# A change to a kernel

A Trainium2 kernel in raw Bass. Each change is traced through the code before it is run; then its result is given, and at the end why.

## The inputs

From the reference program:

~~~python
D_MODEL = 1024
BATCH = 1
SEQ = 256
DEPTH = 1
GRID_W = 64
CTX_LEN = 256
HGRN_HEADS = 8
HGRN_EXPAND = 128
HGRN_DIM = HGRN_HEADS * HGRN_EXPAND
HGRN_HEAD_V = HGRN_DIM // HGRN_HEADS
CONV_DIM = D_MODEL
CONV_WIDTH = 31
FFN_DIM = 2816
N_MOD = 9
IN_COLS = 5 * HGRN_DIM + 2 * CONV_DIM
EPS = 1e-6
kernel_name = "hybrid_hgrn2_conformer_dit_block"
_drawn_inputs = setup_inputs
def setup_inputs(seed: int = 0) -> dict:
    key = jax.random.key(seed)
    ks = jax.random.split(key, 32)
    nrm = lambda k, shape, s: jax.random.normal(k, shape, jnp.float32) * s
    D, L = D_MODEL, DEPTH
    lb_base = jnp.linspace(-1.0, 1.0, L + 1, dtype=jnp.float32)[:, None, None]
    return {
        "x": nrm(ks[0], (BATCH, SEQ, D), 1.0),
        "c": nrm(ks[1], (BATCH, D), 1.0),
        "ctx": nrm(ks[2], (BATCH, CTX_LEN, D), 1.0),
        "c_ctx": nrm(ks[3], (D,), 1.0),
        "w_ada": nrm(ks[4], (L, D, N_MOD * D), D ** -0.5),
        "b_ada": nrm(ks[5], (L, N_MOD * D), 0.02),
        "norm_ffn1": 1.0 + nrm(ks[6], (L, D), 0.05),
        "w_ffn1_up": nrm(ks[7], (L, D, 2 * FFN_DIM), D ** -0.5),
        "w_ffn1_down": nrm(ks[8], (L, FFN_DIM, D), FFN_DIM ** -0.5),
        "norm_mix": 1.0 + nrm(ks[9], (L, D), 0.05),
        "w_in": nrm(ks[10], (L, D, IN_COLS), D ** -0.5),
        "lb_logits": lb_base + nrm(ks[11], (L + 1, 2, HGRN_DIM), 0.1),
        "hgrn_norm": 1.0 + nrm(ks[12], (L, HGRN_HEAD_V), 0.05),
        "w_dw": nrm(ks[13], (L, CONV_WIDTH, CONV_DIM), CONV_WIDTH ** -0.5),
        "b_dw": nrm(ks[14], (L, CONV_DIM), 0.02),
        "conv_ln_g": 1.0 + nrm(ks[15], (L, CONV_DIM), 0.05),
        "conv_ln_b": nrm(ks[16], (L, CONV_DIM), 0.02),
        "w_proj_a": nrm(ks[17], (L, HGRN_DIM, D), HGRN_DIM ** -0.5),
        "w_proj_b": nrm(ks[18], (L, CONV_DIM, D), CONV_DIM ** -0.5),
        "w_gate": nrm(ks[19], (L, D, 2 * D), D ** -0.5),
        "b_gate": nrm(ks[20], (L, 2 * D), 0.02),
        "w_o": nrm(ks[21], (L, D, D), D ** -0.5),
        "norm_ffn2": 1.0 + nrm(ks[22], (L, D), 0.05),
        "w_ffn2_up": nrm(ks[23], (L, D, 2 * FFN_DIM), D ** -0.5),
        "w_ffn2_down": nrm(ks[24], (L, FFN_DIM, D), FFN_DIM ** -0.5),
        "final_norm": 1.0 + nrm(ks[25], (D,), 0.05),
    }
def setup_inputs(seed=0):
    import zlib
    import numpy as np
    out = dict(_drawn_inputs(seed))
    spreads = {}
    factors = {'ctx': 8.0,
     'c_ctx': 8.0,
     'norm_mix': 2.928,
     'hgrn_norm': 4.674,
     'b_dw': 8.0,
     'conv_ln_g': 16.849,
     'conv_ln_b': 42.33,
     'b_gate': 8.0,
     'norm_ffn2': 3.007}
    for name, (base, spread) in spreads.items():
        noise = np.random.default_rng([zlib.crc32(name.encode()), seed]).standard_normal(out[name].shape)
        drawn = base * np.exp(spread * noise) if base else spread * noise
        out[name] = __import__('jax').numpy.asarray(drawn.astype(out[name].dtype))
    for name, factor in factors.items():
        out[name] = (out[name] * factor).astype(out[name].dtype)
    return out
~~~

## The kernel

This version passes the check below. Parts that the changes do not touch are left out, as marked.

~~~python
from contextlib import ExitStack
import numpy as np
import concourse.bass as bass
from concourse import mybir
F32 = mybir.dt.float32
F32R = mybir.dt.float32r
U8 = mybir.dt.uint8
ACT = mybir.ActivationFunctionType
ALU = mybir.AluOpType
AX = mybir.AxisListType
P = 128
D = 1024
KC = D // P
T = 256
F = 2816
FC = F // P
# ... lines 17 to 20 left out
ADA = 72
EPS = 1e-6
HG = 4
SUMS = (0, 1, 3, 4)
V_N1, V_NM, V_N2, V_NF = 0, 8, 16, 24
# ... lines 26 to 53 stand in the diff
SPLIT_POOL = (VV, QQ)
def layer(nc, d):
    with ExitStack() as ctx:
        def sem(name):
            return ctx.enter_context(nc.semaphore(name))
        base = (nc.sbuf_base + 31) // 32 * 32
        slab = ctx.enter_context(nc.sbuf_tensor("slab", [P, (nc.sbuf_usable_end - base) // 4 - 16], F32))
        def at(name, shape, offset, dt=F32):
            return nc.alloc_sbuf_tensor_at(name, [P, *shape], dt, offset=base + offset)
        KB = 1024
        h = at("h", [2, KC, T], 0)
        uh = at("uh", [2, KC, T], 16 * KB, F32R)
        ul = at("ul", [2, KC, T], 32 * KB, F32R)
        raw = at("raw", [4, 8, P], 48 * KB)
# ... lines 68 to 73 stand in the diff
        act2_h = at("act2_h", [FC, T], M, F32R)
        act2_l = at("act2_l", [FC, T], M + 22 * KB, F32R)
        q = at("q", [HEADS, T], M)
        khat = at("khat", [2, HG, T], M)
        kdec = at("kdec", [2, HEADS, T], M + 8 * KB)
# ... lines 79 to 99 left out
        hb = at("hb", [KC, T], 0)
        yb = at("yb", [KC, T], 0)
        ga = at("ga", [KC, T], M + 56 * KB)
        ta = at("ta", [2, 512], M + 96 * KB)
# ... lines 104 to 109 stand in the diff
        vecs = at("vecs", [V_END], S0)
        wdw = at("wdw", [TAPS, KC], S0 + 736)
        masks = at("masks", [7, P], S0 + 736, U8)
        mod = at("mod", [ADA, 2], S0 + 1760)
# ... lines 114 to 126 stand in the diff
        ident_in, masks_in, masks_made = sem("ident_in"), sem("masks_in"), sem("masks_made")
        out_sent = sem("out_sent")
# ... lines 129 to 143 stand in the diff
        uf_made, uh_made, ul_made = sem("uf_made"), sem("uh_made"), sem("ul_made")
        out_made = sem("out_made")
        conv_step = sem("conv_step")
        z_step = sem("z_step")
# ... lines 148 to 165 left out
        def lo_wait(eng, n, i=0, per=0):
            a, b = SPLIT_POOL
            if n < a:
                eng.wait_ge(lo_dve, n + 1 + per * i)
            elif n < b:
                eng.wait_ge(lo_pool, n + 1 - a + per * i)
            else:
                eng.wait_ge(lo_dve, n + 1 - (b - a) + per * i)
# ... lines 174 to 211 left out
        def _(sp):
            def load(n, src, k=8, i=0, per=0, shape=None):
                if n >= 4:
                    lo_wait(sp, n - 4, i, per)
                dst = raw[:, n % 4, 0:k]
# ... lines 217 to 237 stand in the diff
                load(GLU + 2 * c + 1, w_in[48 + c])
            for j in range(8):
                load(VV + j, d["w_v"][j // 4, j % 4], 8, shape=2)
            sp.dma_start(ident[:], d["ident"]).then_inc(ident_in, 16)
            sp.dma_start(masks_f[:], d["masks"]).then_inc(masks_in, 16)
# ... lines 243 to 253 left out
            for c in range(KC):
                load(PA + c, d["proj_a"][c])
            for c in range(KC):
                load(WO + c, d["w_o"][c])
# ... lines 258 to 264 stand in the diff
                sp.dma_start(d["out"][c], h[:, 1, c]).then_inc(out_sent, 16)
            sp.wait_ge(out_sent, 16 * KC)
        @block.scalar
        def _(act):
            def hi(n, k=8, i=0, per=0):
                act.wait_ge(raw_in[n % 4], 16 * (n // 4 + 1) + 4 * per * i)
                if n >= 4:
                    act.wait_ge(unit_done, n - 3 + per * i)
                nc.scalar.activation(wh[:, n % 4, 0:k], raw[:, n % 4, 0:k], ACT.Copy).then_inc(hi_made, 1)
            def func(g, dst, src, f, i=0, per=0, unit=0, uper=0, sig=act_made, **kw):
                act.wait_ge(unit_done, unit + 1 + uper * i)
                if g >= 2:
                    act.wait_ge(bank_read, g - 1 + per * i)
                nc.scalar.activation(dst, src, f, **kw).then_inc(sig, 1)
            def square(which, halves, c):
# ... lines 280 to 283 left out
                src = h[:, halves, c]
                dst = ta[:, c % 2, 2 * T - w:2 * T].rearrange("p (a t) -> p a t", t=T)
                nc.scalar.activation(dst, src, ACT.Square).then_inc(sq_made, 1)
            def root(which, a, b, bk=7):
                act.wait_ge(stat_made, which + 1)
                nc.scalar.activation(rstd[:, a:b], ps[:, bk, a:b], ACT.Sqrt, scale=1.0 / D,
                                     bias=eps[:]).then_inc(rms_made, 1)
            def u_hi(which, halves, c):
                act.wait_ge(uf_made, 8 * which + c + 1)
                w = T * (halves.stop - halves.start)
# ... lines 294 to 325 stand in the diff
                ks = ahead(units, after)
# ... lines 327 to 336 stand in the diff
            root(2, 0, T, 5)
            for c in range(KC):
                hi(GLU + 2 * c + 2)
                hi(GLU + 2 * c + 3)
# ... lines 341 to 343 left out
            for c in range(2):
                for j in range(4):
                    hi(VV + 4 * c + j + 2)
                act.wait_ge(unit_done, VV + 4 * c + 4)
# ... lines 348 to 354 left out
            def state_copy(j):
                act.wait_ge(state_ps, j + 1)
                nc.scalar.activation(state[:, j], ps[:, 5, 0:2 * P].rearrange("p (a e) -> p a e", a=2), ACT.Copy,
                                     scale=-1.0).then_inc(state_made, 1)
            for j in range(8):
# ... lines 360 to 365 left out
                nc.scalar.activation(tb[:, j % 2], ps[:, 4], ACT.Copy).then_inc(turned_read, 1)
# ... lines 367 to 371 left out
                if j == 6:
                    act.wait_ge(ln_ps, 2)
                    nc.scalar.activation(rstd[:, T:2 * T], ps[:, 7, 0:T], ACT.Sqrt, scale=1.0 / D,
                                         bias=eps[:]).then_inc(ln_act, 1)
# ... lines 376 to 397 left out
            def z_act(c):
# ... lines 399 to 401 left out
                nc.scalar.activation(tb[:, c % 2, 0:T], hb[:, c], ACT.Sigmoid, scale=vecs[:, V_LNG + c:V_LNG + c + 1],
                                     bias=vecs[:, V_LNB + c:V_LNB + c + 1]).then_inc(zs_made, 1)
# ... lines 404 to 411 left out
            for j in range(8):
                hi(GA + j + 2)
                g = G_GA + j
                func(g, ta[:, j % 2, 0:T], ps[:, bank(g), 0:T], ACT.Sigmoid, unit=GA + j,
                     bias=vecs[:, V_BGATE + j:V_BGATE + j + 1])
# ... lines 417 to 424 left out
            def o_root(b):
# ... lines 426 to 428 left out
                nc.scalar.activation(orms[:].rearrange("p (a h) t -> p a (h t)", a=2),
                                     ps[:, 6 - 2 * b:8 - 2 * b], ACT.Sqrt, scale=1.0 / P,
                                     bias=eps[:]).then_inc(orms_made, 1)
            def o_hi(b):
                act.wait_ge(of_made, b + 1)
                nc.scalar.activation(ozh[:, HG * b:HG * b + HG], onorm[:], ACT.Copy).then_inc(ozh_made, 1)
            tasks = {2: [(o_square, 0)], 3: [(o_root, 0)], 4: [(o_hi, 0), (o_square, 1)], 5: [(o_root, 1)],
                     6: [(o_hi, 1)]}
            for c in range(KC):
# ... lines 438 to 440 left out
                func(g, ta[:, c % 2, 0:T], ps[:, bank(g), 0:T], ACT.Sigmoid, unit=PB + 2 * c + 1,
                     bias=vecs[:, V_BGATE + 8 + c:V_BGATE + 9 + c])
# ... lines 443 to 446 left out
            for c in range(KC):
                hi(PA + c + 2)
                act.wait_ge(yf_made, c + 1)
                nc.scalar.activation(yh[:, c], tb[:, c % 2, 0:T], ACT.Copy).then_inc(yh_made, 1)
            nc.scalar.preload_act_table(ACT.Sqrt)
            for c in range(KC):
                hi(WO + c + 2)
                act.wait_ge(bank_read, G_WO + c + 1)
                square(3, lat, c)
            root(3, T, 2 * T)
            for c in range(KC):
# ... lines 458 to 472 stand in the diff
            nc.gpsimd.memset(dec[:, 1, :, 0:1], 1.0).then_inc(ready, 1)
            for n in range(*SPLIT_POOL):
                pool.wait_ge(hi_made, n + 1)
                nc.gpsimd.tensor_tensor(wl[:, n % 4], raw[:, n % 4], wh[:, n % 4].bitcast(F32),
                                        ALU.subtract).then_inc(lo_pool, 1)
# ... lines 478 to 481 left out
            for level in range(1, 8):
                m = 1 << (level - 1)
                for gr in range(2):
# ... lines 485 to 493 left out
                    nc.gpsimd.tensor_tensor(x, x, tk, ALU.mult).then_inc(k_up[gr], 1)
                    even, odd, dst = tot_halves(gr, m)
                    nc.gpsimd.tensor_tensor(dst, even, odd, ALU.mult).then_inc(tot_up[gr], 1)
        @block.vector
        def _(dve):
            links = [0]
            def link(ins):
                links[0] += 1
                ins.then_inc(chain, 1)
                dve.wait_ge(chain, links[0])
            def lo(n, k=8, i=0, per=0):
                dve.wait_ge(hi_made, n + 1 + per * i)
                nc.vector.tensor_tensor(wl[:, n % 4, 0:k], raw[:, n % 4, 0:k], wh[:, n % 4, 0:k].bitcast(F32),
# ... lines 507 to 532 stand in the diff
                dve.wait_ge(sq_made, n + 1)
                if c:
                    dve.wait_ge(ssq_made, n)
                    nc.vector.tensor_tensor(ssq[:, a:b], ssq[:, a:b], ta[:, c % 2, a:b], ALU.add).then_inc(ssq_made, 1)
                else:
                    nc.vector.tensor_copy(ssq[:, a:b], ta[:, 0, a:b]).then_inc(ssq_made, 1)
            def invert(which, a, b):
                dve.wait_ge(rms_made, which + 1)
                nc.vector.reciprocal(rstd[:, a:b], rstd[:, a:b]).then_inc(rstd_made, 1)
                dve.wait_ge(rstd_made, which + 1)
# ... lines 543 to 546 left out
            def u_lo(which, halves, c):
                w = T * (halves.stop - halves.start)
                dve.wait_ge(uh_made, 8 * which + c + 1)
                nc.vector.tensor_tensor(ul[:, halves, c], tb[:, c % 2, 2 * T - w:2 * T].rearrange(
                    "p (a t) -> p a t", t=T), uh[:, halves, c].bitcast(F32), ALU.subtract).then_inc(ul_made, 1)
            def normed(which, s, c, sc, shift):
                n = 8 * which + c
                nc.vector.tensor_tensor(ta[:, c % 2, T:2 * T], h[:, s, c], rstd[:, s * T:s * T + T],
                                        ALU.mult).then_inc(t_made, 1)
# ... lines 556 to 573 stand in the diff
                if c < KC:
                    if c >= 2:
                        dve.wait_ge(ul_made, c - 1)
                    affine(0, c, 0, t_first[:, 0, c], 0, 0)
# ... lines 578 to 589 stand in the diff
                                            ALU.mult).then_inc(bank_read, 1)
                    dve.wait_ge(bank_read, g + 1 + 2 * i)
                    j = js + j0 + s
                    at_j = j0 + s + 2 * i
                    hj = ah[:, bass.ds(at_j, 1)] if per else ah[:, at_j:at_j + 1]
                    lj = al[:, bass.ds(at_j, 1)] if per else al[:, at_j:at_j + 1]
                    f = tb[:, s, 0:w].unsqueeze(1)
# ... lines 597 to 608 stand in the diff
                units = list(units)
                w = T * (halves.stop - halves.start)
                ks = ahead(units, after)
# ... lines 612 to 624 stand in the diff
                                                       ALU.mult, ALU.add)
# ... lines 626 to 642 stand in the diff
                if c < 7:
                    lo(GLU + 2 * c + 2)
                    lo(GLU + 2 * c + 3)
                normed(2, 0, c, 1, 3)
                g = G_GLU + c
                dve.wait_ge(act_made, acts(g))
                nc.vector.tensor_tensor(glu[:, c, PAD:PAD + T], ps[:, bank(g), 0:T], ta[:, c % 2, 0:T],
                                        ALU.mult).then_inc(bank_read, 1)
# ... lines 651 to 653 left out
            def convolve(count):
                for _ in range(count):
# ... lines 656 to 658 left out
                    src = glu[:, c, tap:tap + T]
# ... lines 660 to 675 left out
            for j in range(16):
# ... lines 677 to 682 left out
                nc.vector.tensor_scalar(f, ta[:, j % 2, 0:T], oml, lb, ALU.mult, ALU.add).then_inc(z_step, 1)
                fl = tot1[gr][:, 1 - way, hl]
                nc.vector.tensor_scalar(fl, ta[:, j % 2, T:2 * T], oml, lb, ALU.mult, ALU.add).then_inc(bank_read, 1)
                dve.wait_ge(z_step, 3 * j + 1)
                if way == 0:
                    dst, src = dec[:, 0, j % 2, T - 2::-1], f[:, T - 1:0:-1]
                else:
                    dst, src = dec[:, 1, j % 2, 1:T], f[:, 0:T - 1]
                nc.vector.tensor_tensor_scan(dst, src, src, 1.0, ALU.mult, ALU.bypass).then_inc(z_step, 1)
# ... lines 692 to 784 left out
            for j in range(8):
# ... lines 786 to 788 left out
                nc.vector.tensor_copy(ga[:, j], ta[:, j % 2, 0:T]).then_inc(bank_read, 1)
                scan_step()
                z_dve(j)
            def o_dve(b):
# ... lines 793 to 797 left out
                nc.vector.scalar_tensor_tensor(onorm[:], onorm[:], col(V_HN), gout[:, HG * b:HG * b + HG],
                                               ALU.mult, ALU.mult).then_inc(of_made, 1)
            def o_lo(b):
                dve.wait_ge(ozh_made, b + 1)
                nc.vector.tensor_tensor(ozl[:, HG * b:HG * b + HG], onorm[:],
                                        ozh[:, HG * b:HG * b + HG].bitcast(F32), ALU.subtract).then_inc(ozl_made, 1)
            tasks = {3: (o_dve, 0), 4: (o_lo, 0), 5: (o_dve, 1), 6: (o_lo, 1)}
            for c in range(KC):
# ... lines 806 to 809 left out
                nc.vector.tensor_tensor(yb[:, c], ps[:, bank(g) + 1, 0:T], ta[:, c % 2, 0:T], ALU.mult).then_inc(bank_read, 1)
# ... lines 811 to 815 left out
            for c in range(KC):
                lo(PA + c + 2)
                g = G_PA + c
                dve.wait_ge(unit_done, PA + c + 1)
                nc.vector.tensor_tensor(tb[:, c % 2, 0:T], ps[:, bank(g), 0:T], ga[:, c], ALU.mult).then_inc(bank_read, 1)
                dve.wait_ge(bank_read, g + 1)
                nc.vector.tensor_tensor(tb[:, c % 2, 0:T], tb[:, c % 2, 0:T], yb[:, c], ALU.add).then_inc(yf_made, 1)
                dve.wait_ge(yh_made, c + 1)
                nc.vector.tensor_tensor(yl[:, c], tb[:, c % 2, 0:T], yh[:, c].bitcast(F32),
                                        ALU.subtract).then_inc(yl_made, 1)
            for c in range(KC):
                lo(WO + c + 2)
                g = G_WO + c
                dve.wait_ge(unit_done, WO + c + 1)
                nc.vector.scalar_tensor_tensor(h[:, 1, c], ps[:, bank(g), 0:T], mod[:, 40 + c, 1:2], h[:, 1, c],
                                               ALU.mult, ALU.add).then_inc(bank_read, 1)
# ... lines 832 to 834 left out
            invert(3, T, 2 * T)
            for c in range(KC + 1):
                if c < KC:
                    normed(3, 1, c, 2, 6)
# ... lines 839 to 846 stand in the diff
                                               ALU.mult, ALU.mult).then_inc(out_made, 1)
        @block.tensor
        def _(pe):
            def three(out, w_hi, w_lo, x_hi, x_lo, start, stop):
# ... lines 851 to 853 left out
            def unit(n, out, xs, k0=0, k=8, start=True, stop=True, i=0, per=0, need=None):
                lo_wait(pe, n, i, per)
                for j in range(k):
                    if need is not None:
                        pe.wait_ge(ul_made, need + j + 1)
                    x = three(out, wh[:, n % 4, j], wl[:, n % 4, j], *xs(k0 + j),
                              start=start and j == 0, stop=stop and j == k - 1)
                x.then_inc(unit_done, 1)
            def free(g, i=0, per=0):
                if g >= 2:
                    pe.wait_ge(bank_read, g - 1 + per * i)
            def out512(b):
# ... lines 866 to 915 stand in the diff
                g = G_GLU + c
                free(g)
                unit(GLU + 2 * c, ps[:, bank(g), 0:T], u_lat, need=8 if c == 0 else None)
                unit(GLU + 2 * c + 1, ps[:, bank(g) + 1, 0:T], u_lat)
            pe.wait_ge(ul_made, 24)
            for c in range(2):
                pe.wait_ge(bank_read, G_GLU if c == 0 else G_V)
                for j in range(4):
                    n = VV + 4 * c + j
                    lo_wait(pe, n)
# ... lines 926 to 934 left out
                    x.then_inc(unit_done, 1)
# ... lines 936 to 1053 left out
            for c in range(KC):
                g = G_WO + c
                free(g)
                if c == 0:
                    pe.wait_ge(yl_made, 8)
                unit(WO + c, ps[:, bank(g), 0:T], lambda k: (yh[:, k], yl[:, k]))
# ... lines 1060 to 1067 stand in the diff
    k, n = w.shape
    return np.ascontiguousarray(w.reshape(k // P, P, n // P, P).transpose(2, 1, 0, 3))
def _columns(x):
    return x.reshape(-1, P).T
def kernel(**inputs):
# ... lines 1073 to 1088 left out
    arrays = {
        "x": tokens(a["x"][0]),
        "ctx": tokens(a["ctx"][0]),
        "cvec": np.stack([_columns(a["c_ctx"]), _columns(a["c"][0])], axis=2),
        "vecs": np.concatenate(
            [_columns(a[n].reshape(-1)) for n in ("norm_ffn1", "norm_mix", "norm_ffn2", "final_norm", "b_ada",
                                                  "b_gate", "lb_logits", "hgrn_norm", "b_dw", "conv_ln_g",
                                                  "conv_ln_b")], axis=1),
# ... lines 1097 to 1103 stand in the diff
        "w_v": w_in[:, 3 * D:4 * D].reshape(4, 2, P, 2, 512).transpose(3, 0, 2, 1, 4),
        "gate": _units(a["w_gate"][0]),
        "proj_a": _units(a["w_proj_a"][0]),
        "proj_b": _units(a["w_proj_b"][0]),
        "w_o": _units(a["w_o"][0]),
# ... lines 1109 to 1118 left out
~~~

## The check

Each version is built for the chip and then run in the instruction-level simulator with its race detector on. The run must end, and the outputs must be finite and agree with the reference within bounds. A version can fail by a data race, a semaphore race, a deadlock, NaN or inf, wrong values, a read of memory that it has not written, or a refusal by the build. The simulator fills memory that was never written with NaN and refuses most reads of bytes that still belong to an earlier tile.

## Change 1, to the kernel above

~~~diff
--- before.py
+++ after.py
@@ -26,28 +26,22 @@
 V_BADA, V_BGATE, V_LB, V_HN = 32, 104, 120, 152
 V_BDW, V_LNG, V_LNB, V_END = 153, 161, 169, 177
 UP1, DOWN1, GLU, VV, ZZ, QQ, GO, GA, PB, PA, WO, UP2, DOWN2, UNITS = (
-    16, 104, 140, 156, 164, 180, 188, 196, 204, 220, 228, 236, 280, 304)
+    0, 44, 68, 84, 92, 108, 116, 124, 132, 148, 156, 164, 208, 232)
 (G_UP1, G_DOWN1, G_GLU, G_V, G_Z, G_Q, G_GO, G_GA, G_PB, G_PA, G_WO, G_UP2, G_DOWN2) = (
     0, 22, 30, 38, 40, 56, 64, 72, 80, 88, 96, 104, 126)
 DOWN_K = (8, 8, 6)
 ADA_FIRST = 16
 ADA_UP = 44
-def down1_units():
-    a = ADA_FIRST + ADA_UP
+ADA_BOTH = 24
+def down_units():
     for c in range(KC):
         k0 = 0
         for k in DOWN_K:
             yield c, k0, k
             k0 += k
-        for _ in range(2 if c % 2 else 1):
-            yield None, a, KC
-            a += 1
-def down2_units():
-    for c in range(KC):
-        k0 = 0
-        for k in DOWN_K:
-            yield c, k0, k
-            k0 += k
+def ada_beside(c):
+    a = ADA_FIRST + ADA_UP + c + c // 2
+    return range(a, a + 1 + c % 2)
 def ahead(units, after):
     ks = [k for _, _, k in units] + after
     return ks[2:len(units) + 2]
@@ -68,6 +62,9 @@
         wh = at("wh", [4, 8, P], 64 * KB, F32R)
         wl = at("wl", [4, 8, P], 80 * KB, F32R)
         M = 96 * KB
+        cb = at("cb", [2, D], M + 16 * KB)
+        ada0 = at("ada0", [ADA_FIRST, KC, P], M + 24 * KB)
+        ada_raw = at("ada_raw", [2, D], M + 88 * KB)
         t_first = at("t_first", [2, KC, T], M)
         act_h = at("act_h", [FC, 2, T], M, F32R)
         act_l = at("act_l", [FC, 2, T], M + 44 * KB, F32R)
@@ -104,6 +101,7 @@
         tb = at("tb", [2, 512], M + 100 * KB)
         ssq = at("ssq", [512], M + 104 * KB)
         rstd = at("rstd", [512], M + 106 * KB)
+        junk = at("junk", [D], M + 104 * KB)
         tot4 = at("tot4", [2, 2, HG, T // 4], M + 104 * KB)
         osq = at("osq", [HG, T], M + 104 * KB)
         S0 = M + 108 * KB
@@ -114,13 +112,13 @@
         ones = at("ones", [P], S0 + 2336)
         cvec = at("cvec", [KC, 2], S0 + 2848)
         csil = at("csil", [KC, 2], S0 + 2912)
-        cc = at("cc", [KC, 2, 2], S0 + 3712, F32R)
+        dots = at("dots", [12, 2], S0 + 3712)
         scale = at("scale", [3, KC, 2], S0 + 2976)
         half_gate = at("half_gate", [2, KC, 2], S0 + 3168)
         lbt = at("lbt", [6, 16], S0 + 3296)
         eps = at("eps", [1], S0 + 3680)
         ps = ctx.enter_context(nc.psum_tensor("ps", [P, 8, 512], F32))
-        dummy = slab
+        csil_all = ps[:, 4:8].rearrange("p (x k) n -> p x (k n)", x=2)
         raw_in = [sem(f"raw_in{i}") for i in range(4)]
         small_in = sem("small_in")
         x_in = sem("x_in")
@@ -129,15 +127,20 @@
         hi_made = sem("hi_made")
         lo_dve, lo_pool = sem("lo_dve"), sem("lo_pool")
         unit_done = sem("unit_done")
-        ada_done = sem("ada_done")
+        cvec_in = sem("cvec_in")
+        ada0_in = [sem(f"ada0_in{a}") for a in range(ADA_FIRST // 2)]
+        ada_in = [sem("ada_in0"), sem("ada_in1")]
+        ada0_done = sem("ada0_done")
+        dot_both, dot_made = sem("dot_both"), sem("dot_made")
+        dots_read = sem("dots_read")
+        cb_in, csil_ps = sem("cb_in"), sem("csil_ps")
         bank_read = sem("bank_read")
         act_made = sem("act_made")
         acth_made, actl_made = sem("acth_made"), sem("actl_made")
         ready = sem("ready")
-        csil_made, cc_hi, cc_lo = sem("csil_made"), sem("cc_hi"), sem("cc_lo")
+        csil_made = sem("csil_made")
         exp_made = sem("exp_made")
         chain = sem("chain")
-        mod_made = sem("mod_made")
         sq_made, ssq_made = sem("sq_made"), sem("ssq_made")
         stat_made, rms_made, rstd_made = sem("stat_made"), sem("rms_made"), sem("rstd_made")
         t_made, tf_made = sem("t_made"), sem("tf_made")
@@ -217,21 +220,46 @@
                 if shape:
                     dst = dst.rearrange("p k c -> p (k c)").rearrange("p (a b) -> p a b", a=shape)
                 sp.dma_start(dst, src).then_inc(raw_in[n % 4], 16)
-            sp.dma_start(cvec[:], d["cvec"]).then_inc(small_in, 16)
+            def load_first(a):
+                sp.dma_start(ada0[:, a:a + 2], d["ada0"][:, a:a + 2]).then_inc(ada0_in[a // 2], 16)
+            sp.dma_start(cvec[:], d["cvec"]).then_inc(cvec_in, 16)
+            load_first(0)
+            load_first(2)
+            sp.dma_start(h[:, 0], d["ctx"]).then_inc(x_in, 16)
+            load_first(4)
+            sp.dma_start(h[:, 1], d["x"]).then_inc(x_in, 16)
+            for a in range(6, ADA_FIRST, 2):
+                load_first(a)
             sp.dma_start(vecs[:], d["vecs"]).then_inc(small_in, 16)
             sp.dma_start(wdw[:], d["wdw"]).then_inc(small_in, 16)
-            sp.dma_start(h[:, 0], d["ctx"]).then_inc(x_in, 16)
-            sp.dma_start(h[:, 1], d["x"]).then_inc(x_in, 16)
-            for a in range(ADA_FIRST):
-                load(a, d["ada"][a])
+            for s in range(4):
+                load(UP1 + s, d["up1"][s])
+            c_rows = bass.AP(d["c_rows"].tensor, d["c_rows"].offset, [[0, P], [1, 2 * D]])
+            sp.dma_start(cb[:].rearrange("p x n -> p (x n)"), c_rows).then_inc(cb_in, 16)
+            def load_ada(a, src, i=0, per=0):
+                if a >= 2:
+                    sp.wait_ge(dot_made, a - 1 + per * i)
+                elif a == 0:
+                    sp.wait_ge(uh_made, KC)
+                sp.dma_start(ada_raw[:, a % 2], src).then_inc(ada_in[a % 2], 16)
             def one(t, at):
                 return t[bass.ds(at, 1)].rearrange("o p k c -> (o p) k c")
-            with sp.Fori(0, 11) as i:
-                for s in range(4):
-                    load(UP1 + 2 * s, one(d["up1"], 4 * i + s), i=i, per=8)
-                    load(UP1 + 2 * s + 1, one(d["ada"], 4 * i + (ADA_FIRST + s)), i=i, per=8)
-            for n, (c, k0, k) in enumerate(down1_units(), DOWN1):
-                load(n, d["ada"][k0] if c is None else d["down1"][c, :, k0:k0 + k], k)
+            for a in range(2):
+                load_ada(a, d["ada"][a])
+            with sp.Fori(0, 10) as i:
+                for s in (0, 2):
+                    for e in (s, s + 1):
+                        load(UP1 + 4 + e, one(d["up1"], 4 * i + (4 + e)), i=i, per=4)
+                    for e in (s, s + 1):
+                        load_ada(2 + e, d["ada"][bass.ds(4 * i + (2 + e), 1)].rearrange("o p n -> (o p) n"), i, 4)
+            for a in (ADA_UP - 2, ADA_UP - 1):
+                load_ada(a, d["ada"][a])
+            for n, (c, k0, k) in enumerate(down_units(), DOWN1):
+                load(n, d["down1"][c, :, k0:k0 + k], k)
+                if k0 + k == FC:
+                    last = ada_beside(c).start - ADA_FIRST + 2
+                    for a in range(ada_beside(c - 1).start - ADA_FIRST + 2 if c else ADA_UP, last):
+                        load_ada(a, d["ada"][a])
             w_in = d["w_in"]
             for c in range(KC):
                 load(GLU + 2 * c, w_in[40 + c])
@@ -258,7 +286,7 @@
             with sp.Fori(0, 11) as i:
                 for s in range(4):
                     load(UP2 + s, one(d["up2"], 4 * i + s), i=i, per=4)
-            for n, (c, k0, k) in enumerate(down2_units(), DOWN2):
+            for n, (c, k0, k) in enumerate(down_units(), DOWN2):
                 load(n, d["down2"][c, :, k0:k0 + k], k)
             for c in range(KC):
                 sp.wait_ge(out_made, c + 1)
@@ -294,32 +322,33 @@
                 nc.scalar.activation(uh[:, halves, c], tb[:, c % 2, 2 * T - w:2 * T].rearrange(
                     "p (a t) -> p a t", t=T), ACT.Copy).then_inc(uh_made, 1)
             both, con, lat = slice(0, 2), slice(0, 1), slice(1, 2)
-            act.wait_ge(small_in, 48)
-            act.wait_ge(chain, 2)
-            nc.scalar.activation(lbt[:, 1:3], lbt[:, 1:3], ACT.Exp).then_inc(exp_made, 1)
+            nc.scalar.preload_act_table(ACT.Silu)
+            act.wait_ge(cvec_in, 16)
             nc.scalar.activation(csil[:], cvec[:], ACT.Silu).then_inc(csil_made, 1)
-            act.wait_ge(csil_made, 1)
-            nc.scalar.activation(cc[:, :, 0], csil[:], ACT.Copy).then_inc(cc_hi, 1)
             nc.scalar.preload_act_table(ACT.Sqrt)
             act.wait_ge(ready, 2)
             act.wait_ge(x_in, 32)
             for c in range(KC):
                 square(0, both, c)
-                hi(c)
-            root(0, 0, 2 * T)
-            for c in range(KC, ADA_FIRST + 2):
-                hi(c)
+            root(0, 0, 2 * T, 1)
+            act.wait_ge(chain, 2)
+            nc.scalar.activation(lbt[:, 1:3], lbt[:, 1:3], ACT.Exp).then_inc(exp_made, 1)
+            hi(UP1)
+            hi(UP1 + 1)
+            nc.scalar.preload_act_table(ACT.Silu)
             for c in range(KC):
                 u_hi(0, both, c)
-            nc.scalar.preload_act_table(ACT.Silu)
-            def up_body(first, g0, i, per, w, stride):
+            act.wait_ge(cb_in, 16)
+            for x in range(2):
+                nc.scalar.activation(csil_all[:, x], cb[:, x], ACT.Silu).then_inc(csil_ps, 1)
+            def up_body(first, g0, i, per, w):
                 for s in range(2):
-                    for e in range(2 * stride):
-                        hi(first + 2 * stride * s + e + 2, i=i, per=per)
-                    func(g0 + s, ta[:, s, 0:w], ps[:, 2 * s, 0:w], ACT.Silu, i, 2, first + stride * (2 * s + 1), per)
-            up_body(UP1, G_UP1, 0, 0, 512, 2)
+                    for e in range(2):
+                        hi(first + 2 * s + e + 2, i=i, per=per)
+                    func(g0 + s, ta[:, s, 0:w], ps[:, 2 * s, 0:w], ACT.Silu, i, 2, first + 2 * s + 1, per)
+            up_body(UP1, G_UP1, 0, 0, 512)
             with act.Fori(0, 10) as i:
-                up_body(UP1 + 8, G_UP1 + 2, i, 8, 512, 2)
+                up_body(UP1 + 4, G_UP1 + 2, i, 4, 512)
             nc.scalar.preload_act_table(ACT.Sqrt)
             def down_body(first, units, after, g0, which, halves):
                 units = list(units)
@@ -327,10 +356,10 @@
                 for e, (c, k0, k) in enumerate(units):
                     if e < len(ks):
                         hi(first + e + 2, ks[e])
-                    if c is not None and k0 + k == FC:
+                    if k0 + k == FC:
                         act.wait_ge(bank_read, g0 + c + 1)
                         square(which, halves, c)
-            down_body(DOWN1, down1_units(), [8, 8], G_DOWN1, 1, both)
+            down_body(DOWN1, down_units(), [8, 8], G_DOWN1, 1, both)
             root(1, T, 2 * T)
             for c in range(KC):
                 u_hi(1, lat, c)
@@ -458,15 +487,16 @@
                 u_hi(3, lat, c)
             nc.scalar.preload_act_table(ACT.Silu)
             with act.Fori(0, 11) as i:
-                up_body(UP2, G_UP2, i, 4, T, 1)
+                up_body(UP2, G_UP2, i, 4, T)
             nc.scalar.preload_act_table(ACT.Sqrt)
-            down_body(DOWN2, down2_units(), [], G_DOWN2, 4, lat)
+            down_body(DOWN2, down_units(), [], G_DOWN2, 4, lat)
             root(4, T, 2 * T)
         @block.gpsimd
         def _(pool):
             nc.gpsimd.memset(ones[:], 1.0).then_inc(ready, 1)
             nc.gpsimd.memset(eps[:], EPS).then_inc(ready, 1)
             pool.wait_ge(unit_done, GLU)
+            pool.wait_ge(dot_made, ADA - ADA_FIRST)
             nc.gpsimd.memset(glu[:, :, 0:PAD], 0.0)
             nc.gpsimd.memset(glu[:, :, PAD + T:GLUW], 0.0).then_inc(ready, 1)
             nc.gpsimd.memset(dec[:, 0, :, T - 1:T], 1.0)
@@ -507,26 +537,37 @@
                                         ALU.subtract).then_inc(lo_dve, 1)
             def col(o):
                 return vecs[:, o:o + 1]
-            dve.wait_ge(small_in, 48)
-            l0, l1 = vecs[:, V_LB:V_LB + 16], vecs[:, V_LB + 16:V_LB + 32]
-            link(nc.vector.tensor_tensor(lbt[:, 0], l0, l1, ALU.max))
-            nc.vector.tensor_tensor(lbt[:, 1], l0, lbt[:, 0], ALU.subtract)
-            link(nc.vector.tensor_tensor(lbt[:, 2], l1, lbt[:, 0], ALU.subtract))
-            dve.wait_ge(exp_made, 1)
-            link(nc.vector.tensor_tensor(lbt[:, 3], lbt[:, 1], lbt[:, 2], ALU.add))
-            link(nc.vector.reciprocal(lbt[:, 0], lbt[:, 3]))
-            link(nc.vector.tensor_tensor(lbt[:, 4], lbt[:, 1], lbt[:, 0], ALU.mult))
-            link(nc.vector.tensor_scalar(lbt[:, 5], lbt[:, 4], -1.0, 1.0, ALU.mult, ALU.add))
-            def modulation(a, b, bk):
-                src = ps[:, bk, 0:4 * (b - a)].rearrange("p (a x t) -> p a x t", x=2, t=2)
-                bias = vecs[:, V_BADA + a:V_BADA + b].unsqueeze(2).to_broadcast([P, b - a, 2])
-                link(nc.vector.tensor_tensor(mod[:, a:b], src[:, :, 0], bias, ALU.add))
-                link(nc.vector.tensor_tensor(mod[:, a:b], src[:, :, 1], mod[:, a:b], ALU.add))
-            def gain(which, m, norm):
-                g = vecs[:, norm:norm + 8].unsqueeze(2).to_broadcast([P, KC, 2])
-                link(nc.vector.scalar_tensor_tensor(scale[:, which], mod[:, 8 * m:8 * m + 8], 1.0, g, ALU.add, ALU.mult))
-            def half(which, m):
-                link(nc.vector.tensor_scalar(half_gate[:, which], mod[:, 8 * m:8 * m + 8], 0.5, None, ALU.mult))
+            def gain(which, m, norm, w=0):
+                g = vecs[:, norm:norm + 8].unsqueeze(2).to_broadcast([P, KC, 2 - w])
+                link(nc.vector.scalar_tensor_tensor(scale[:, which, :, w:2], mod[:, 8 * m:8 * m + 8, w:2], 1.0, g,
+                                                    ALU.add, ALU.mult))
+            def half(which, m, w=0):
+                link(nc.vector.tensor_scalar(half_gate[:, which, :, w:2], mod[:, 8 * m:8 * m + 8, w:2], 0.5, None,
+                                             ALU.mult))
+            def dot(a, slot, ways, i=0, per=0):
+                dve.wait_ge(ada_in[a % 2], 16 * (a // 2 + 1) + 8 * per * i)
+                if a:
+                    dve.wait_ge(dot_made, a + per * i)
+                src = ada_raw[:, a % 2]
+                if ways == 2:
+                    nc.vector.tensor_tensor_reduce(out=junk[:], in0=src, in1=csil_all[:, 0], scale=1.0, scalar=0.0,
+                                                   op0=ALU.mult, op1=ALU.add,
+                                                   accum_out=dots[:, slot, 0:1]).then_inc(dot_both, 1)
+                    dve.wait_ge(dot_both, a + 1 + per * i)
+                nc.vector.tensor_tensor_reduce(out=src, in0=src, in1=csil_all[:, 1], scale=1.0, scalar=0.0,
+                                               op0=ALU.mult, op1=ALU.add,
+                                               accum_out=dots[:, slot, 1:2]).then_inc(dot_made, 1)
+            def add_bias(a, n, ways, i=0, per=0, k=0):
+                dve.wait_ge(dot_made, a + n + per * i)
+                if per:
+                    to = mod[:, bass.ds(per * i + (ADA_FIRST + a), n), 2 - ways:2]
+                    bias = vecs[:, bass.ds(per * i + (V_BADA + ADA_FIRST + a), n)]
+                else:
+                    to = mod[:, ADA_FIRST + a:ADA_FIRST + a + n, 2 - ways:2]
+                    bias = vecs[:, V_BADA + ADA_FIRST + a:V_BADA + ADA_FIRST + a + n]
+                nc.vector.tensor_tensor(to, dots[:, 0:n, 2 - ways:2], bias.unsqueeze(2).to_broadcast([P, n, ways]),
+                                        ALU.add).then_inc(dots_read, 1)
+                dve.wait_ge(dots_read, k + 1 + i)
             def add_squares(which, w, c):
                 n = 8 * SUMS.index(which) + c
                 a, b = 2 * T - w, 2 * T
@@ -556,18 +597,28 @@
                 dve.wait_ge(t_made, n - 8 + 1)
                 affine(which, c, s, ta[:, c % 2, T:2 * T], sc, shift).then_inc(uf_made, 1)
             both, con, lat = slice(0, 2), slice(0, 1), slice(1, 2)
-            dve.wait_ge(cc_hi, 1)
-            nc.vector.tensor_tensor(cc[:, :, 1], csil[:], cc[:, :, 0].bitcast(F32), ALU.subtract).then_inc(cc_lo, 1)
             for c in range(KC):
                 add_squares(0, 2 * T, c)
-                lo(c)
             invert(0, 0, 2 * T)
             for c in range(KC):
                 nc.vector.tensor_tensor(t_first[:, :, c], h[:, :, c], rstd[:].rearrange("p (a t) -> p a t", t=T),
                                         ALU.mult).then_inc(tf_made, 1)
-                lo(KC + c)
-            dve.wait_ge(unit_done, ADA_FIRST)
-            modulation(0, ADA_FIRST, 4)
+            dve.wait_ge(small_in, 32)
+            l0, l1 = vecs[:, V_LB:V_LB + 16], vecs[:, V_LB + 16:V_LB + 32]
+            link(nc.vector.tensor_tensor(lbt[:, 0], l0, l1, ALU.max))
+            nc.vector.tensor_tensor(lbt[:, 1], l0, lbt[:, 0], ALU.subtract)
+            link(nc.vector.tensor_tensor(lbt[:, 2], l1, lbt[:, 0], ALU.subtract))
+            lo(UP1)
+            lo(UP1 + 1)
+            dve.wait_ge(exp_made, 1)
+            link(nc.vector.tensor_tensor(lbt[:, 3], lbt[:, 1], lbt[:, 2], ALU.add))
+            link(nc.vector.reciprocal(lbt[:, 0], lbt[:, 3]))
+            link(nc.vector.tensor_tensor(lbt[:, 4], lbt[:, 1], lbt[:, 0], ALU.mult))
+            link(nc.vector.tensor_scalar(lbt[:, 5], lbt[:, 4], -1.0, 1.0, ALU.mult, ALU.add))
+            dve.wait_ge(ada0_done, ADA_FIRST)
+            bias = vecs[:, V_BADA:V_BADA + ADA_FIRST].unsqueeze(2).to_broadcast([P, ADA_FIRST, 2])
+            link(nc.vector.tensor_tensor(mod[:, 0:ADA_FIRST], ps[:, 0, 0:2 * ADA_FIRST].rearrange(
+                "p (a t) -> p a t", t=2), bias, ALU.add))
             gain(0, 1, V_N1)
             dve.wait_ge(tf_made, KC)
             for c in range(KC + 1):
@@ -578,12 +629,10 @@
                     affine(0, c, 1, t_first[:, 1, c], 0, 0).then_inc(uf_made, 1)
                 if c:
                     u_lo(0, both, c - 1)
-                if c in (1, 2):
-                    lo(UP1 + c - 1)
-            def up_body(first, g0, j0, i, per, w, ah, al, js, stride):
+            def up_body(first, g0, j0, i, per, w, ah, al, js, after=None):
                 for s in range(2):
-                    for e in range(2 * stride):
-                        lo(first + 2 * stride * s + e + 2, i=i, per=per)
+                    for e in range(2):
+                        lo(first + 2 * s + e + 2, i=i, per=per)
                     g = g0 + s
                     dve.wait_ge(act_made, acts(g) + 2 * i)
                     nc.vector.tensor_tensor(tb[:, s, 0:w], ta[:, s, 0:w], ps[:, 2 * s + 1, 0:w],
@@ -597,12 +646,22 @@
                     nc.vector.tensor_copy(hj, f).then_inc(acth_made, 1)
                     dve.wait_ge(acth_made, j + 1 + 2 * i)
                     nc.vector.tensor_tensor(lj, f, hj.bitcast(F32), ALU.subtract).then_inc(actl_made, 1)
+                    if after:
+                        after(s)
             ah, al = (x[:].rearrange("p f a t -> p f (a t)") for x in (act_h, act_l))
-            up_body(UP1, G_UP1, 0, 0, 0, 512, ah, al, 0, 2)
-            with dve.Fori(0, 10) as i:
-                up_body(UP1 + 8, G_UP1 + 2, 2, i, 8, 512, ah, al, 0, 2)
-            dve.wait_ge(unit_done, DOWN1)
-            modulation(ADA_FIRST, ADA_FIRST + ADA_UP, 5)
+            def dots_beside(a, k, ways, i=0, per=0):
+                def after(s):
+                    dot(a + 2 * s, 2 * s, ways, i, per)
+                    dot(a + 2 * s + 1, 2 * s + 1, ways, i, per)
+                    if s:
+                        add_bias(a, 4, ways, i, per, k)
+                return after
+            dve.wait_ge(csil_ps, 2)
+            up_body(UP1, G_UP1, 0, 0, 0, 512, ah, al, 0, dots_beside(0, 0, 2))
+            with dve.Fori(0, 5) as i:
+                up_body(UP1 + 4, G_UP1 + 2, 2, i, 4, 512, ah, al, 0, dots_beside(4, 1, 2, i, 4))
+            with dve.Fori(0, 5) as i:
+                up_body(UP1 + 24, G_UP1 + 12, 12, i, 4, 512, ah, al, 0, dots_beside(24, 6, 1, i, 4))
             half(0, 2)
             gain(1, 4, V_NM)
             def down_body(first, units, after, g0, gates, which, halves):
@@ -612,13 +671,15 @@
                 for e in range(len(units)):
                     if e < len(ks):
                         lo(first + e + 2, ks[e])
-                    down_epilogue(first, units, e, g0, gates, which, halves, w)
+                    c, k0, k = units[e]
+                    if k0 + k == FC:
+                        down_epilogue(c, first + e, g0, gates, which, halves, w)
+                        if g0 == G_DOWN1:
+                            for a in ada_beside(c):
+                                dot(a - ADA_FIRST, a - ADA_FIRST - ADA_UP, 1)
                 add_squares(which, w, KC - 1)
-            def down_epilogue(first, units, e, g0, gates, which, halves, w):
-                c, k0, k = units[e]
-                if c is None or k0 + k < FC:
-                    return
-                dve.wait_ge(unit_done, first + e + 1)
+            def down_epilogue(c, n, g0, gates, which, halves, w):
+                dve.wait_ge(unit_done, n + 1)
                 for j, s in enumerate(range(halves.start, halves.stop)):
                     x = nc.vector.scalar_tensor_tensor(h[:, s, c], ps[:, bank(g0 + c), j * T:j * T + T],
                                                        half_gate[:, gates, c, s:s + 1], h[:, s, c],
@@ -626,17 +687,16 @@
                 x.then_inc(bank_read, 1)
                 if c:
                     add_squares(which, w, c - 1)
-            down_body(DOWN1, down1_units(), [8, 8], G_DOWN1, 0, 1, both)
+            down_body(DOWN1, down_units(), [8, 8], G_DOWN1, 0, 1, both)
             invert(1, T, 2 * T)
             for c in range(KC + 1):
                 if c < KC:
                     normed(1, 1, c, 1, 3)
                 if c:
                     u_lo(1, lat, c - 1)
-            dve.wait_ge(unit_done, GLU)
-            modulation(ADA_FIRST + ADA_UP, ADA, 6)
-            gain(2, 7, V_N2)
-            half(1, 8)
+            add_bias(ADA_UP, ADA - ADA_FIRST - ADA_UP, 1, k=11)
+            gain(2, 7, V_N2, 1)
+            half(1, 8, 1)
             invert(2, 0, T)
             dve.wait_ge(ready, 4)
             for c in range(KC):
@@ -839,8 +899,8 @@
                 if c:
                     u_lo(3, lat, c - 1)
             with dve.Fori(0, 11) as i:
-                up_body(UP2, G_UP2, 0, i, 4, T, act2_h, act2_l, 22, 1)
-            down_body(DOWN2, down2_units(), [], G_DOWN2, 1, 4, lat)
+                up_body(UP2, G_UP2, 0, i, 4, T, act2_h, act2_l, 22)
+            down_body(DOWN2, down_units(), [], G_DOWN2, 1, 4, lat)
             invert(4, T, 2 * T)
             for c in range(KC):
                 nc.vector.scalar_tensor_tensor(h[:, 1, c], h[:, 1, c], col(V_NF + c), rstd[:, T:2 * T],
@@ -866,50 +926,40 @@
                 return ps[:, b].rearrange("p (a t) -> p a t", a=2)
             u_both = lambda k: (uh[:, :, k], ul[:, :, k])
             u_lat = lambda k: (uh[:, 1, k], ul[:, 1, k])
-            def ada(n, bk, col, i=0, per=0):
-                lo_wait(pe, n, i, per)
-                def cols(w):
-                    return ps[:, bk, bass.ds(col + 2 * per * i, w)] if per else ps[:, bk, col:col + w]
-                for k in range(KC):
-                    nc.tensor.matmul(cols(4), wh[:, n % 4, k], cc[:, k].rearrange("p x t -> p (x t)"),
-                                     start=(k == 0), stop=False)
-                    x = nc.tensor.matmul(cols(2), wl[:, n % 4, k], cc[:, k, 0], start=False, stop=(k == KC - 1))
-                x.then_inc(unit_done, 1)
             def statistics(which, a, b, bk=7):
                 if which != 2:
                     pe.wait_ge(ssq_made, 8 * SUMS.index(which) + 8)
                 nc.tensor.matmul(ps[:, bk, a:b], ones[:], ssq[:, a:b], start=True, stop=True).then_inc(stat_made, 1)
-            pe.wait_ge(cc_lo, 1)
+            pe.wait_ge(csil_made, 1)
             pe.wait_ge(ready, 1)
             for a in range(ADA_FIRST):
-                if a == 6:
-                    statistics(0, 0, 2 * T)
-                ada(a, 4, 4 * a)
-            def up_body(first, g0, i, per, w, stride, xs, need=None):
+                if a == 11:
+                    statistics(0, 0, 2 * T, 1)
+                pe.wait_ge(ada0_in[a // 2], 16)
+                for k in range(KC):
+                    x = nc.tensor.matmul(ps[:, 0, 2 * a:2 * a + 2], ada0[:, a, k], csil[:, k], start=(k == 0),
+                                         stop=(k == KC - 1))
+                x.then_inc(ada0_done, 1)
+            def up_body(first, g0, i, per, w, xs, need=None):
                 for s in range(2):
                     g = g0 + s
                     free(g, i, 2)
                     for e in range(2):
                         b = 2 * s + e
-                        n = first + stride * b
-                        unit(n, out512(b) if w == 512 else ps[:, b, 0:w], xs, i=i, per=per,
+                        unit(first + b, out512(b) if w == 512 else ps[:, b, 0:w], xs, i=i, per=per,
                              need=need if b == 0 else None)
-                        if stride == 2:
-                            ada(n + 1, 5, 2 * (n - UP1), i, per)
-            up_body(UP1, G_UP1, 0, 0, 512, 2, u_both, need=0)
+            up_body(UP1, G_UP1, 0, 0, 512, u_both, need=0)
             with pe.Fori(0, 10) as i:
-                up_body(UP1 + 8, G_UP1 + 2, i, 8, 512, 2, u_both)
+                up_body(UP1 + 4, G_UP1 + 2, i, 4, 512, u_both)
             def down_body(first, units, g0, js, xs, view):
                 for n, (c, k0, k) in enumerate(units, first):
-                    if c is None:
-                        ada(n, 6, 4 * (k0 - ADA_FIRST - ADA_UP))
-                        continue
                     if k0 == 0:
                         free(g0 + c)
                     if c == 0:
                         pe.wait_ge(actl_made, js + k0 + k)
                     unit(n, view(bank(g0 + c)), xs, k0, k, start=(k0 == 0), stop=(k0 + k == FC))
-            down_body(DOWN1, down1_units(), G_DOWN1, 0, lambda k: (act_h[:, k], act_l[:, k]), out512)
+            down_body(DOWN1, down_units(), G_DOWN1, 0, lambda k: (act_h[:, k], act_l[:, k]), out512)
+            pe.wait_ge(dot_made, ADA - ADA_FIRST)
             statistics(1, T, 2 * T)
             statistics(2, 0, T, 5)
             for c in range(KC):
@@ -1060,8 +1110,8 @@
             statistics(3, T, 2 * T)
             pe.wait_ge(ul_made, 32)
             with pe.Fori(0, 11) as i:
-                up_body(UP2, G_UP2, i, 4, T, 1, u_lat)
-            down_body(DOWN2, down2_units(), G_DOWN2, 22, lambda k: (act2_h[:, k], act2_l[:, k]),
+                up_body(UP2, G_UP2, i, 4, T, u_lat)
+            down_body(DOWN2, down_units(), G_DOWN2, 22, lambda k: (act2_h[:, k], act2_l[:, k]),
                       lambda b: ps[:, b, 0:T])
             statistics(4, T, 2 * T)
 def _units(w):
@@ -1097,7 +1147,9 @@
         "wdw": a["w_dw"][0].reshape(TAPS, KC, P).transpose(2, 0, 1),
         "masks": masks,
         "ident": np.eye(P, dtype=np.float32),
-        "ada": _units(a["w_ada"][0]),
+        "c_rows": np.stack([a["c_ctx"], a["c"][0]]),
+        "ada0": _units(a["w_ada"][0][:, :ADA_FIRST * P]).transpose(1, 0, 2, 3),
+        "ada": a["w_ada"][0][:, ADA_FIRST * P:].T.reshape(ADA - ADA_FIRST, P, D),
         "up1": pairs(a["w_ffn1_up"][0]),
         "down1": _units(a["w_ffn1_down"][0]),
         "w_in": _units(w_in),
~~~

### Trace

1. Hunks in order.
- Constants: 72 ADA units leave the unit stream, so UP1=0, DOWN1=44, GLU=68, UNITS=232. `down_units` and `ada_beside` replace the two generators.
- Buffers: `cb`, `ada0`, `ada_raw` and `junk` are new; `dots` replaces `cc`; `csil_all` views PSUM banks 4-7.
- Semaphores: `cvec_in`, `ada0_in`, `ada_in`, `ada0_done`, `dot_both`, `dot_made`, `dots_read`, `cb_in`, `csil_ps` added; `ada_done`, `cc_hi`, `cc_lo`, `mod_made` removed.
- SP: new load order, `c_rows` broadcast, `load_ada` between weight loads.
- Scalar: Silu of `cb` into PSUM; Exp moved; statistics 0 in bank 1.
- Pool: one more wait. Vector: `dot`, `add_bias`, and columns limited by `w`.
- Tensor: 16 fp32 units into bank 0, later ones dropped; waits `dot_made` 56.
- Host: `c_rows`, `ada0`, transposed `ada`.

2. Unit renumbering. The shift is 72, a multiple of 4, so the n%4 slots stay aligned. In the UP1 loop, `load(UP1 + 4 + e, ..., per=4)` and `hi` at `16 * (n // 4 + 1) + 4 * per * i` advance one load per slot per trip, 16 each. The last trip, i=9, loads 40-43; `hi` and `lo` reach 45, and the down body starts at 46. `func` waits for unit first+2s+2, covering both halves of the pair. The counts agree.

3. Overlaps within M. `t_first` is 16 KiB (M..M+16), `cb` 8 KiB (..24), `ada0` 16·8·128·4 = 64 KiB (..88), `ada_raw` 8 KiB (..96), where `ta` begins. `act_h` and `act_l` (44 KiB each, M..M+88) cover the first three. Could Vector overwrite `cb` or `ada0` before their readers finish? `dve.wait_ge(ada0_done, ADA_FIRST)` and `dve.wait_ge(csil_ps, 2)` both stand before the first `up_body`, so Tensor and Scalar have finished reading.

4. `junk` is 4 KiB at M+104 KiB, exactly over `ssq` and `rstd`. Only `ways == 2` dots write it, a=0..23, inside the up phase. By then `ssq` has been consumed by statistics 0 (`stat_made`, then `rms_made`), and `rstd` by `t_first` (`dve.wait_ge(tf_made, KC)`). Phase 1 rewrites `ssq` from the copy at c=0, after the `dot_both` waits. Down-phase dots have ways 1 and write in place. So the overlap never meets live sums.

5. Dot counts. Static body: a=0..3; first loop 4..23; second 24..43; down: `ada_beside` gives 60, 61-62, 63, 64-65, ... 70-71, hence a=44..55, slots 0..11. `dot_both` reaches 24. `ada_in` waits 16(a//2+1)+32i; each trip has two loads per parity, so that fits. `dots_read` targets are 1, 2..6, 7..11, 12, with k = 0, 1+i, 6+i, 11. `dots` holds 12 slots, 96 bytes, inside the 128 that `cc` had.

6. Reuse of `ada_raw`. Load a waits `dot_made` >= a-1, which means dot a-2 finished, its in-place write included. The first reducer reads the raw row, then `dve.wait_ge(dot_both, ...)` precedes the in-place second. Each parity thus has one transfer in flight, so no other increment can meet its wait.

7. Is there a cycle among SP, Scalar and Vector? Start: `load_ada(0)` waits `uh_made` 8; raw 0-3 and `cb` are issued before it, and the first normalisation needs nothing after it. Trip 0: units 4, 5 load, then row 2 waits dot 0, which follows `lo` 2, 3 only. `lo` 4, 5 then have their data. Units 6, 7 follow rows 2, 3 (dots 0, 1), already done when `lo` 6 is wanted. Last trip: row 43 waits dot 41, which Vector does before asking for `lo` 44.

8. The same in the down phase. After c=0, SP loads rows 44, 45 (dots 42, 43 done in the loop). After c=1, row 46 waits dot 44, which follows `lo(48)`; unit 48 was issued before that row. After c=2, rows 47, 48 wait dots 45, 46, and Vector reaches those after `lo` 51, already issued. At c=7, row 55 waits dot 53, done at c=6; the GLU loads follow. No circle forms.

9. Start-up order. Vector runs `add_squares`, `invert`, `t_first`, then the links to chain 2; Scalar runs squares, root, then `wait_ge(chain, 2)`, Exp, `hi` 0 and 1. Vector's `lo` 0, 1 precede its `exp_made` wait, and Scalar's Exp needs only chain 2. This advances. `small_in` has two transfers and its printed wait is 32. Exp now runs after a Sqrt preload; the Trainium skill's ScalarE page says the compiler back end places a table load before an activation that needs one.

10. PSUM. Bank 0 holds 32 modulation columns. Could Tensor's UP1 overwrite them first? `free(0)` waits for nothing and `lo(UP1)` precedes the read, but `need=0` makes the first matmul wait `ul_made` 1, after the gain that follows the bank 0 read. Bank 1's statistics were read by root 0 before that. A first-matmul flag clears bits only, and each group of 8 ends before the next begins, so no sum is lost.

11. Banks 4-7. Scalar writes them, Vector reads them through dot 55, and the up phase uses banks 0-3. `bank()` is left out, so its down-phase banks cannot be checked line by line; the old code kept ADA results in bank 6 across that phase and statistics in 5 and 7 after it. Tensor's `pe.wait_ge(dot_made, ADA - ADA_FIRST)` precedes statistics in 7 and 5. Each `tensor_tensor_reduce` has one PSUM input, within the limit of one that the PSUM page states; a read spanning two banks is allowed by the advanced-details page.

12. `ada_raw` against later buffers. `glu` and `dec` addresses are left out. Pool waits 56 dots before its memsets; Vector passes `add_bias(ADA_UP, 12, ...)` first; Scalar's later work follows Tensor units behind the same wait; `ident` and `masks_f` follow the load of VV+7, which needs Pool's `lo` of VV+3, after Pool's wait. The ordering holds wherever they lie.

13. Values. `ada[a][p][n]` = w_ada[n, 2048+128a+p], dotted with silu of row n order in `cb`; x=0 is c_ctx, x=1 is c, as in `cvec`. `ada0` becomes [p, a, k, c], giving lhsT [128, 128] against `csil[:, k]`. Are context columns lost? Both ways cover mod 16..39: half(0,2) reads 16-23, shift 3 reads 24-31, gain(1,4) reads 32-39. From 40 on, printed readers take column 1 only: `mod[:, 40 + c, 1:2]`, gain(2, ..., 1), half(1, 8, 1), and `normed(3, 1, ...)`. Nothing unwritten is read.

14. Weighing. No fault was traced. The riskiest new access is `junk` over `ssq` and `rstd`, closed by `dve.wait_ge(tf_made, KC)` and ways 1 in the down phase; next is csil in banks 4-7, closed by Tensor's wait for 56 dots. What remains open is the unseen `bank()` and builder acceptance of `tensor_tensor_reduce`. The version is expected to pass.

Verdict before the run: it passes the check (chance of passing: 85 in 100).

### Result

The version passed the check.

## Why change 1 passed

A near version failed with a semaphore race:

~~~text
SemaphoreRace: PE (I-3693) waits for semaphore $114 ada0_in >= 16, which can be met by SP (I-115) (incremented it to 16) and also by SP (I-123) (incremented it to 112): on hardware the wait may pass after either.
~~~

From that version to this one (the hunks that bear on the fault; 5 others are left out):

~~~diff
--- before.py
+++ after.py
@@ -491,4 +497,5 @@
             nc.gpsimd.memset(eps[:], EPS).then_inc(ready, 1)
             pool.wait_ge(unit_done, GLU)
+            pool.wait_ge(dot_made, ADA - ADA_FIRST)
             nc.gpsimd.memset(glu[:, :, 0:PAD], 0.0)
             nc.gpsimd.memset(glu[:, :, PAD + T:GLUW], 0.0).then_inc(ready, 1)
@@ -597,5 +604,5 @@
                 nc.vector.tensor_tensor(t_first[:, :, c], h[:, :, c], rstd[:].rearrange("p (a t) -> p a t", t=T),
                                         ALU.mult).then_inc(tf_made, 1)
-            dve.wait_ge(small_in, 48)
+            dve.wait_ge(small_in, 32)
             l0, l1 = vecs[:, V_LB:V_LB + 16], vecs[:, V_LB + 16:V_LB + 32]
             link(nc.vector.tensor_tensor(lbt[:, 0], l0, l1, ALU.max))
~~~

The easiest place to break was the opening weight loads. SP issues all eight `ada0` transfers with nothing waiting between them, and Tensor starts on the first pair before the others have landed. What keeps this right is one semaphore per transfer: `load_first` ends in `.then_inc(ada0_in[a // 2], 16)` and Tensor waits `pe.wait_ge(ada0_in[a // 2], 16)`. Only one transfer can raise each counter, so 16 has one meaning.

The near version raised a single `ada0_in` from several transfers, as the counts in its message show; the hunk that split it is among those left out. Its message says the wait for 16 can be met by SP I-115 (raising it to 16) and by SP I-123 (raising it to 112, the seventh transfer). The DMA page gives the reason: the engines of a transfer finish independently, so later transfers' early increments can fill the count before the first has landed. The rule comes from that page, and the message applies it.

The change also gives `cvec` its own `cvec_in`: the near version's `dve.wait_ge(small_in, 48)` asked for three transfers on `small_in`, and its other waits on that semaphore are not shown. Now `small_in` has two transfers and `dve.wait_ge(small_in, 32)` needs both. `ada_in` is safe differently: `sp.wait_ge(dot_made, a - 1 + per * i)` leaves one transfer in flight per parity. A simulator pass says nothing final about the chip; not run there.

The trace in hindsight. Outcome right, but no step tested `ada0_in`, where the near version failed. Step 6 made that argument for `ada_in` and holds; step 9 touched `small_in`; step 14 named `junk` and csil as riskiest instead.

Step 7, "Last trip: row 43": SP's last trip, i=9, loads rows 38 to 41; rows 42 and 43 follow the loop. The order dot 41 before `lo` 44 still holds. Step 7, "which follows `lo` 2, 3 only": dot 0 also follows `lo` 0 and 1, `csil_ps` 2 and the first pair's activation; none needs row 2, so no cycle arises.

Step 2, "The shift is 72": that holds from GLU on; UP1 moves by 16 and DOWN1 by 60. Both are multiples of 4, so the slots still align.

Step 11 left `bank()` open as unseen, and step 14 left acceptance of `tensor_tensor_reduce` open; the pass settles both for this build and the simulator only.

To carry over. When a change adds several DMA loads issued back to back and consumers that start on the first, check that each partial wait is on a semaphore only that transfer can raise, that the wait asks for the total of all transfers on it, or that every increment it does not count is ordered after the wait or after the increments it counts.
